# A change to a kernel

A Trainium2 kernel in Tile. Each change is traced through the code before it is run; then its result is given, and at the end why.

## The inputs

From the reference program:

~~~python
D_MODEL = 1024
BATCH = 1
SEQ = 1024
DEPTH = 1
DEC_BATCH = 8
DEC_SEQ = 8
PAST_LEN = 256
PAGE_SIZE = 128
RET_HEADS = 4
RET_DK = 128
RET_DV = 256
RET_QK = RET_HEADS * RET_DK
RET_V = RET_HEADS * RET_DV
RET_CHUNK = 128
ROPE_BASE = 10000.0
POOL_WINDOWS = (2, 4, 8, 16)
POOL_GROUPS = 4
POOL_GDIM = 128
POOL_WIDTH = POOL_GROUPS * POOL_GDIM
POOL_BUF = 15
NSA_HEADS = 8
NSA_KV_HEADS = 2
NSA_GROUP = NSA_HEADS // NSA_KV_HEADS
NSA_DH = 64
NSA_WIDTH = NSA_HEADS * NSA_DH
NSA_KV = NSA_KV_HEADS * NSA_DH
L_CMP = 32
L_SEL = 64
N_SEL = 16
WINDOW = 512
Q_BLOCK = 128
FORCE_SCORE = 1e4
N_BUCKETS = 32
MAX_DIST = 128
EPS = 1e-6
IN_SIZES = (RET_QK, RET_QK, RET_V, RET_V,
            POOL_WIDTH, POOL_WIDTH,
            NSA_WIDTH, NSA_KV, NSA_KV, NSA_KV, NSA_KV, NSA_KV, NSA_KV, 3 * NSA_HEADS, NSA_WIDTH,
            3 * D_MODEL)
D_IN = sum(IN_SIZES)
kernel_name = "hybrid_retention_pool_nsa_decoder_step"
~~~

The reference program's inputs, by name, type and shape:

~~~text
x_prompt: float32 [1, 1024, 1024]
x_sample: float32 [8, 8, 1024]
state_ret: float32 [1, 8, 4, 128, 256]
state_pool: float32 [1, 8, 15, 512]
cache_win: float32 [1, 8, 256, 2, 2, 64]
cache_cmp: float32 [1, 20, 128, 2, 2, 64]
cache_sel: float32 [1, 20, 128, 2, 2, 64]
page_table: int32 [8, 2]
norm_gain: float32 [1, 1024]
w_in: float32 [1, 1024, 8984]
w_pool: float32 [1, 4, 128, 128]
pool_scale: float32 [1, 512]
pe_cmp: float32 [1, 32, 2, 2, 64]
w_ck: float32 [1, 64, 64]
w_cv: float32 [1, 64, 64]
w_br_a: float32 [1, 1024, 1024]
w_br_b: float32 [1, 512, 1024]
w_br_c: float32 [1, 512, 1024]
w_out: float32 [1, 1024, 1024]
rel_bias: float32 [32, 8]
final_gain: float32 [1024]
~~~

## The kernel

This version passes the check below. Parts that the changes do not touch are left out, as marked.

~~~python
import math
from contextlib import ExitStack
import numpy as np
import concourse.bass as bass
import concourse.tile as tile
from concourse import mybir
F32 = mybir.dt.float32
F16 = mybir.dt.float16
BF16 = mybir.dt.bfloat16
I32 = mybir.dt.int32
AF = mybir.ActivationFunctionType
ALU = mybir.AluOpType
PSUM = bass.MemoryType.PSUM
DRAM = bass.MemoryType.DRAM
P = 128
NTOK = 1088
NT = 9
# ... lines 18 to 25 left out
IWS = 1.0 / 64.0
# ... lines 27 to 32 left out
C_NQ = 4096
# ... lines 34 to 41 left out
def shape_constants():
# ... lines 43 to 45 left out
    a4 = np.zeros((P, 4), f32)
# ... lines 47 to 87 left out
class Kern:
# ... lines 89 to 96 left out
    def nm(self, s):
        self.n += 1
        return f"{s}_{self.n}"
    def pool(self, es, name, bufs=1, space=None, side=None):
        kw = {"reuse_waits": "tile"}
        if space is not None:
            kw["space"] = space
        if side is not None:
            kw["side"] = side
        return es.enter_context(self.tc.tile_pool(name=name, bufs=bufs, **kw))
    def run(self):
# ... lines 108 to 110 left out
        with ExitStack() as es:
            self.kvstore(es)
            with ExitStack() as e1:
                self.phase_kv(e1)
            rp = self.pool(right, "gate", side="right")
# ... lines 116 to 123 left out
        with ExitStack() as eo:
            self.smc = self.pool(eo, "smc")
            with ExitStack() as es:
                self.retention(es, self.pool(es, "rps", bufs=1, space=PSUM))
# ... lines 128 to 135 stand in the diff
            self.post(self)
    def wsplit(self, hi, lo, raw):
        nc = self.nc
        nc.scalar.activation(hi, raw, AF.Copy, scale=WS)
        nc.vector.scalar_tensor_tensor(lo, raw, WS, hi, op0=ALU.mult, op1=ALU.subtract)
# ... lines 141 to 153 left out
    def load_t(self, pool, cols, tag, bufs):
        nc = self.nc
        n = sum(x[1] for x in cols)
        hi = pool.tile([P, 8, n], F16, tag=tag + "h", name=self.nm(tag + "h"), bufs=bufs)
        lo = pool.tile([P, 8, n], F16, tag=tag + "l", name=self.nm(tag + "l"), bufs=bufs)
        w = self.d["w_in"][0]
        for k in range(8):
            raw = self.wp.tile([P, 1024], F32, tag="raw", name=self.nm("raw"), bufs=3)
            o = 0
            for c0, m in cols:
                nc.sync.dma_start(raw[:, o:o + m], w[k * P:(k + 1) * P, c0:c0 + m])
                o += m
            self.wsplit(hi[:, k, :], lo[:, k, :], raw[:, :n])
        return hi, lo
    def proj_t(self, out, hi, lo, t, c0, n):
        nc = self.nc
        m = self.tm(t)
        if t == 8:
            return self.cols2(out, self.xh[:, :, 1024:NTOK], self.xl[:, :, 1024:NTOK], hi, lo, c0, n)
        for k in range(8):
            xh = self.xh[:, k, t * P:t * P + m]
            xl = self.xl[:, k, t * P:t * P + m]
            nc.tensor.matmul(out, xh, hi[:, k, c0:c0 + n], start=(k == 0), stop=False)
            nc.tensor.matmul(out, xh, lo[:, k, c0:c0 + n], start=False, stop=False)
            nc.tensor.matmul(out, xl, hi[:, k, c0:c0 + n], start=False, stop=(k == 7))
    def cols2(self, out, xh, xl, hi, lo, c0, n):
        nc = self.nc
        n2 = n // 2
        for k in range(8):
            for a, b, c in ((xh, hi, 0), (xh, lo, 1), (xl, hi, 2)):
                for s in range(2):
                    cs = slice(c0 + s * n2, c0 + s * n2 + n2)
# ... lines 186 to 195 left out
    def evac(self, out, c0, ps, n, m):
        nc = self.nc
        if m == P:
            nc.scalar.activation(out[:, c0:c0 + n], ps[:, :n], AF.Copy, scale=IWS)
            return
        for s in range(2):
            nc.scalar.activation(out[:64, c0 + s * (n // 2):c0 + (s + 1) * (n // 2)], ps[s * 64:s * 64 + 64, :n // 2],
                                 AF.Copy, scale=IWS)
    @staticmethod
    def tm(t):
        return 64 if t == 8 else P
    def setup(self, es):
        nc, d = self.nc, self.d
        self.cp = self.pool(es, "const")
        self.pp = self.pool(es, "persist")
        self.wp = self.pool(es, "wpipe")
# ... lines 212 to 222 stand in the diff
        self.xl = self.pp.tile([P, 8, NTOK], F16, name="xl")
    def norm_tile(self, xp, ps, gain, t):
        nc, d = self.nc, self.d
        m = self.tm(t)
        x = xp.tile([P, 1024], F32, tag="x", name=self.nm("x"), bufs=2)
        src = d["x_sample"].rearrange("b t c -> (b t) c") if t == 8 else d["x_prompt"][0, t * P:(t + 1) * P, :]
# ... lines 229 to 234 stand in the diff
        self.rsqrt(ss[:m, 1:2], ss[:m, 0:1], 1.0 / 1024)
        nc.vector.scalar_tensor_tensor(xs[:m], x[:m], ss[:m, 1:2], gain[:m], op0=ALU.mult, op1=ALU.mult)
        for q in range(2):
            tp = ps.tile([P, 4, P], F32, tag="tk", name=self.nm("tp"), bufs=2)
            for k in range(4):
                kk = q * 4 + k
                nc.tensor.transpose(tp[:, k, :m], xs[:m, kk * P:(kk + 1) * P], self.ident[:m, :m])
            hi = self.xh[:, q * 4:q * 4 + 4, t * P:t * P + m]
            lo = self.xl[:, q * 4:q * 4 + 4, t * P:t * P + m]
            nc.scalar.copy(hi, tp[:, :, :m])
            nc.vector.tensor_tensor(lo, tp[:, :, :m], hi, op=ALU.subtract)
    def rsqrt(self, out, ss, scale):
        nc = self.nc
        m = out.shape[0]
        nc.vector.tensor_scalar(out, ss, scale, 1e-6, op0=ALU.mult, op1=ALU.add)
        nc.gpsimd.tensor_tensor(out, out, self.half[:m], op=ALU.pow)
    def kvstore(self, es):
        self.ac = self.pool(es, "attc")
        ac = self.ac
        self.kst = ac.tile([P, 8, 1024], F16, name="kst")
        self.qst = ac.tile([P, 8, 1024], F16, name="qst")
        self.vst = ac.tile([P, 8, 2, 2, 2, 64], F16, name="vst")
# ... lines 257 to 262 left out
        self.gate = ac.tile([P, 8, 24], F32, name="gate")
# ... lines 264 to 266 left out
        self.kns = pp.tile([P, 8, 64], F16, name="kns")
        self.vns = pp.tile([P, 2, 2, 64], F16, name="vns")
        self.qsts = pp.tile([P, 8, 8, 8], F16, name="qsts")
        self.gates = pp.tile([P, 4, 3], F32, name="gates")
        self.pm = pp.tile([P, 2], F32, name="pm")
# ... lines 272 to 274 left out
    def bias_tables(self, bp, ps):
# ... lines 276 to 283 left out
            pt = ps.tile([8, 512], F32, tag="pj", name=self.nm("bt"), bufs=3)
# ... lines 285 to 291 left out
        nc.vector.tensor_copy(self.idb, self.ident)
        nc.vector.memset(self.lnb, LN_PS)
        cf = bp.tile([P, 8], F32, name="cf", bufs=1)
        nc.sync.dma_start(cf, d["rel_bias"][31:32, :].broadcast_to([P, 8]))
        nc.vector.tensor_scalar(self.cfar, cf, 8.0, None, op0=ALU.mult)
        for c in range(4):
            tr = bp.tile([P, 2, 256], F32, tag="tr", name=self.nm("tr"))
            nc.sync.dma_start(tr, self.bt_ap(Y0 - 127 + 2 * c * NY, [[1, P], [NY, 2], [1, 256]]))
            nc.gpsimd.tensor_copy(self.tnear[:, 2 * c:2 * c + 2], tr[:, :, ::-1])
        nc.vector.tensor_copy(self.tcmp[:, :, 0:22], self.cfar[:, :, None].to_broadcast([P, 8, 22]))
        nc.vector.memset(self.tcmp[:, :, 32:60], NEG)
        tcr = bp.tile([P, 8, 10], F32, name="tcr", bufs=1)
        with nc.allow_non_contiguous_dma(reason="bias of compressed keys"):
# ... lines 305 to 307 left out
    def cmp_weights(self, bp, ps):
        nc, d = self.nc, self.d
        pe = bp.tile([32, 256], F32, name="pe", bufs=1)
        nc.sync.dma_start(pe, d["pe_cmp"][0].rearrange("l a g d -> l (a g d)"))
        pt = ps.tile([P, 2], F32, tag="cm", name="pmps")
        for a in range(2):
            nc.tensor.matmul(pt[:, a:a + 1], pe[:, a * P:(a + 1) * P], self.a4[:32, 0:1], start=True, stop=True)
        nc.vector.tensor_copy(self.pm, pt)
        for g in range(2):
            for r in range(2):
                nc.sync.dma_start(self.wckd[g * 64:(g + 1) * 64, r, :], d["w_ck"][0])
            nc.sync.dma_start(self.wcvd[g * 64:(g + 1) * 64, :], d["w_cv"][0])
    def bt_ap(self, off, ap):
        b = self.btab[:, :]
        return bass.AP(tensor=b.tensor, offset=b.offset + off, ap=ap)
    def phase_kv(self, es):
        nc, d = self.nc, self.d
        wk = self.pool(es, "kvw")
        kp = self.pool(es, "kvp", bufs=2)
        bp = self.pool(es, "bp", bufs=2, side="right")
        ps = self.pool(es, "kps", bufs=1, space=PSUM)
        gain = kp.tile([P, 1024], F32, name="gain", bufs=1)
# ... lines 330 to 441 stand in the diff
        for g in range(2):
            gr = slice(g * 64, g * 64 + 64)
            kc = ps.tile([P, 32], F32, tag="kc", name=self.nm("kc"))
            nc.tensor.matmul(kc, self.wckd[gr].rearrange("p a c -> p (a c)"), cmt[gr, 0, :], start=True, stop=True)
            nc.scalar.copy(self.kcst[:, g, 0, :], kc)
            nc.vector.tensor_tensor(self.kcst[:, g, 1, :], kc, self.kcst[:, g, 0, :], op=ALU.subtract)
            vc = ps.tile([P, 64], F32, tag="kc", name=self.nm("vc"))
            nc.tensor.matmul(vc, cmr[gr].rearrange("p a c -> p (a c)"), self.wcvd[gr], start=True, stop=True)
            for r in range(4):
# ... lines 451 to 456 stand in the diff
        for i in range(8):
            for g in range(2):
                for r in range(4):
# ... lines 460 to 479 left out
    def cmp_attention(self, i, sp, ps):
        nc = self.nc
        rows = slice(i * P, i * P + P)
        s = ps.tile([P, 8, 32], F32, tag="s", name=self.nm("sc"), bufs=3)
        for h in range(8):
            for hl in range(2):
                nc.tensor.matmul(s[:, h, :], self.qst[:, h, rows], self.kcst[:, h // 4, hl, :],
# ... lines 487 to 489 left out
        nc.vector.tensor_tensor(sc, s, self.tcmp[:, :, r0:r0 + 32], op=ALU.add)
# ... lines 491 to 493 left out
        nc.vector.tensor_tensor(sc, sc, st[:, 0, :, None].to_broadcast([P, 8, 32]), op=ALU.subtract)
        nc.scalar.activation(sc, sc, AF.Exp, bias=self.lnb, scale=0.125)
# ... lines 496 to 515 left out
        nc.vector.tensor_tensor(out, tmp, gate, op=ALU.mult)
    def head_scores(self, i, g, r, sp, ps):
# ... lines 518 to 529 left out
        for br in range(2):
# ... lines 531 to 536 left out
        for br in range(2):
# ... lines 538 to 548 left out
        for c in range(nfs):
# ... lines 550 to 554 left out
            src, dst = (2, 4)[c], 0 if c == nfs - 1 else 4
            self.far(s[:, 512 * c:512 * c + n], pf[:, :n], cf, st[:, src:src + 1], st[:, dst:dst + 1])
        nm = sp.tile([P, 2], F32, tag="nm", name=self.nm("nm"), bufs=4)
# ... lines 558 to 561 left out
        s, nm = sc
# ... lines 563 to 566 left out
        for br in range(2):
# ... lines 568 to 588 left out
    def head_norm(self, i, g, o, l, oc, sp):
# ... lines 590 to 593 left out
        f = l[:, 2].rearrange("p b h -> p (b h)")[:, :, None].to_broadcast([P, 8, 64])
        nc.vector.tensor_tensor(ob.rearrange("p b h c -> p (b h) c"), o.rearrange("p b h c -> p (b h) c"), f,
                                op=ALU.mult)
        nc.gpsimd.tensor_tensor(ob[:, 0], ob[:, 0], oc[:, 4 * g:4 * g + 4, :], op=ALU.add)
        nc.gpsimd.tensor_tensor(ob[:, 0], ob[:, 0], ob[:, 1], op=ALU.add)
        return ob
    def head_out(self, i, g, ob, sp, ps):
        nc = self.nc
        tp = ps.tile([P, 2, P], F32, tag="tr", name=self.nm("to"), bufs=2)
        for jj in range(2):
            nc.tensor.transpose(tp[:, jj, :], ob[:, 0, 2 * jj:2 * jj + 2, :].rearrange("p h c -> p (h c)"), self.ident)
        self.gated(self.gc, slice(2 * g, 2 * g + 2), slice(2 * i, 2 * i + 2), tp, sp)
    def gated(self, dst, js, cs, src, pool):
        nc = self.nc
        nj, ncs = js.stop - js.start, cs.stop - cs.start
        f = dst.rearrange("p j s a c -> p j s (a c)").bitcast(F32)[:, js, cs, :]
# ... lines 610 to 613 left out
        nc.scalar.copy(dst[:, js, cs, 0, :], tv)
        nc.vector.tensor_tensor(dst[:, js, cs, 1, :], tv, dst[:, js, cs, 0, :], op=ALU.subtract)
# ... lines 616 to 619 left out
    def silu_c(self, sp, dst, c0, nj, ps):
        nc = self.nc
        for j in range(nj):
            hi, lo = self.load_c(self.d["w_in"][0][:, c0 + j * P:c0 + j * P + P])
            for s0, n in KSEG:
                pj = ps.tile([P, 512], F32, tag="pj", name=self.nm("pj"), bufs=2)
                self.proj_c(pj[:, :n], hi, lo, s0, n)
                th = sp.tile([P, 384], F32, tag="th", name=self.nm("th"), bufs=1)
                nc.scalar.activation(th[:, :n], pj[:, :n], AF.Tanh, scale=1.0 / 128)
                u = sp.tile([P, 384], F32, tag="tu", name=self.nm("tu"), bufs=1)
                nc.scalar.copy(u[:, :n], pj[:, :n])
                o = dst[:, j, s0 // 64:(s0 + n) // 64, :].rearrange("p s c -> p (s c)")
                nc.gpsimd.tensor_tensor(o, th[:, :n], u[:, :n], op=ALU.mult)
# ... lines 633 to 640 stand in the diff
        idx = sc.tile([P, 16], I32, name="idx")
        self.sidx = idx
        nc.gpsimd.iota(idx, pattern=[[0, 16]], base=0, channel_multiplier=1)
        nc.vector.scalar_tensor_tensor(idx, ptab, 128, idx, op0=ALU.mult, op1=ALU.add)
        yield
# ... lines 646 to 651 left out
        with nc.allow_non_contiguous_dma(reason="bias rows by head and token"):
            for b in range(2):
                pr = slice(b * 64, b * 64 + 64)
                nc.sync.dma_start(tr[pr, 0:256], self.bt_ap(Y0 + 1, [[NY, 8], [1, 8], [1, 256]]))
                nc.sync.dma_start(tr[pr, 256:264], self.bt_ap(Y0 - 7, [[NY, 8], [1, 8], [1, 8]]))
                for h in range(8):
                    pr2 = slice(b * 64 + h * 8, b * 64 + h * 8 + 8)
                    nc.sync.dma_start(tr[pr2, 264:272], self.bt_ap(Y0 + 1 + h * NY, [[1, 8], [32, 8]]))
                yield
        nc.vector.tensor_copy(tcs, tr[:, 0:256][:, ::-1])
        for b in range(2):
            pr = slice(b * 64, b * 64 + 64)
            for tt in range(4):
                c0 = (2 * tt + b) * 8
                nc.vector.tensor_copy(tnw[pr, tt, c0:c0 + 8], tr[pr, 256:264][:, ::-1])
                nc.vector.tensor_copy(tcc[pr, tt, c0:c0 + 8], tr[pr, 264:272][:, ::-1])
            yield
        cmts = rp.tile([P, 2, 64], F32, name="cmts", bufs=1)
        raws = {}
        for c in range(17):
# ... lines 672 to 674 left out
            if c:
                raw = raws.pop(c - 1)
                cm = ps.tile([P, 2, 4], F32, tag="sa", name=self.nm("cms"), bufs=2)
                for a in range(2):
                    nc.tensor.matmul(cm[:, a], raw[:, a * P:(a + 1) * P], self.a4, start=True, stop=True)
                for a in range(2):
                    nc.vector.tensor_scalar(cmts[:, a, 4 * c - 4:4 * c], cm[:, a], self.pm[:, a:a + 1], None,
                                            op0=ALU.add)
            yield
        self.kcs = kcs = sc.tile([P, 2, 2, 64], F16, name="kcs")
        self.vcs = vcs = sc.tile([64, 2, 2, 64], F16, name="vcs")
        for g in range(2):
            gr = slice(g * 64, g * 64 + 64)
            kc = ps.tile([P, 64], F32, tag="sa", name=self.nm("kc"), bufs=2)
            nc.tensor.matmul(kc, self.wckd[gr].rearrange("p a c -> p (a c)"), cmts[gr, 0, :], start=True, stop=True)
            nc.scalar.copy(kcs[:, g, 0, :], kc)
            nc.vector.tensor_tensor(kcs[:, g, 1, :], kc, kcs[:, g, 0, :], op=ALU.subtract)
            vc = ps.tile([64, 64], F32, tag="sa", name=self.nm("vc"), bufs=2)
            nc.tensor.matmul(vc, cmts[gr, 1, :], self.wcvd[gr], start=True, stop=True)
            nc.scalar.copy(vcs[:, g, 0, :], vc)
            nc.vector.tensor_tensor(vcs[:, g, 1, :], vc, vcs[:, g, 0, :], op=ALU.subtract)
            yield
    def gather(self, out, name, c):
# ... lines 698 to 706 stand in the diff
            raws = []
            for b in range(2):
                bb = 2 * tt + b
                raw = sp.tile([P, 2, 2, 256], F32, tag="sraw", name=self.nm("sraw"), bufs=3)
                for pg in range(2):
                    self.gather(raw[:, pg, 0, :], "cache_sel", bb * 2 + pg)
                nc.gpsimd.dma_start(raw[:, :, 1, :], d["cache_win"][0, bb].rearrange("(q p) a g c -> p q (a g c)", p=P))
# ... lines 714 to 716 left out
            for b in range(2):
                kd = sp.tile([P, 2, 2, 2, 2, 2, 64], F16, tag="skd", name=self.nm("skd"))
                for pg in range(2):
                    for br in range(2):
                        kin = raws[b][:, pg, br, 0:128].rearrange("p (g c) -> p g c", c=64)
                        kin = kin[:, :, None, :].to_broadcast([P, 2, 2, 64])
                        nc.scalar.copy(kd[:, pg, br, :, 0], kin)
                        nc.vector.tensor_tensor(kd[:, pg, br, :, 1], kin, kd[:, pg, br, :, 0], op=ALU.subtract)
                vin = raws[b][:, :, :, 128:256].rearrange("p q r (g c) -> p (q r) g c", c=64)
                vo = vs[:, b].rearrange("p q r g a c -> p (q r) g a c")
                nc.scalar.copy(vo[:, :, :, 0], vin)
                nc.vector.tensor_tensor(vo[:, :, :, 1], vin, vo[:, :, :, 0], op=ALU.subtract)
                for br in range(2):
                    tk = ps.tile([P, 8, P], F16, tag="sa", name=self.nm("stk"), bufs=2)
                    for c in range(8):
                        g, hl, pg = c // 4, (c // 2) % 2, c % 2
                        nc.tensor.transpose(tk[:, c, :], kd[:, pg, br, g, hl].rearrange("p a c -> p (a c)"),
                                            self.id16)
                    o = ks[:, b, br].rearrange("p g a k -> p (g a k)")
                    i = tk.rearrange("p a k -> p (a k)")
                    if br:
                        nc.scalar.copy(o, i)
# ... lines 739 to 742 left out
            for b in range(2):
                for g in range(2):
                    r = slice(32 * (2 * b + g), 32 * (2 * b + g) + 32)
# ... lines 746 to 759 left out
            for br in range(2):
                nc.vector.tensor_tensor_reduce(out=s[:, br * 256:br * 256 + 256], in0=s1[:, br], in1=tcs, scale=1.0,
                                               scalar=LOW, op0=ALU.add, op1=ALU.max, accum_out=st[:, br:br + 1])
                nc.vector.tensor_tensor_reduce(out=s[:, 512 + br * 64:576 + br * 64], in0=s2[:, br], in1=tnw[:, tt],
                                               scale=1.0, scalar=st[:, br:br + 1], op0=ALU.add, op1=ALU.max,
# ... lines 765 to 780 left out
            for c in range(4):
                nc.tensor.transpose(ta[:, c, :], s[:, c * P:(c + 1) * P], self.ident)
            tb = ps.tile([P, 2, P], F32, tag="st", name=self.nm("tb"), bufs=1)
            nc.tensor.transpose(tb[:, 0, :], s[:, 512:640], self.ident)
            nc.tensor.transpose(tb[:64, 1, :], s[:, 640:704], self.ident)
            ph = sp.tile([P, 6, P], F16, tag="sph", name=self.nm("sph"))
            pl = sp.tile([P, 6, P], F16, tag="spl", name=self.nm("spl"))
            for dst, src in ((slice(0, 4), ta), (slice(4, 5), tb[:, 0:1])):
                nc.scalar.copy(ph[:, dst], src)
                nc.vector.tensor_tensor(pl[:, dst], src, ph[:, dst], op=ALU.subtract)
            nc.scalar.copy(ph[:64, 5], tb[:64, 1])
            nc.vector.tensor_tensor(pl[:64, 5], tb[:64, 1], ph[:64, 5], op=ALU.subtract)
            o = ps.tile([P, 2, 64], F32, tag="sb", name=self.nm("so"), bufs=2)
            for b in range(2):
                for g in range(2):
                    r = slice(32 * (2 * b + g), 32 * (2 * b + g) + 32)
                    tp = (0, r.start)
                    rhs = [vs[:, b, c % 2, c // 2, g] for c in range(4)] + [self.vns[:, g], vcs[:, g]]
# ... lines 799 to 806 left out
            nc.vector.tensor_reduce(oc[:, 0, :], o.rearrange("p a c -> p c a"), axis=mybir.AxisListType.X, op=ALU.add)
            nc.vector.tensor_copy(oc[:, 1, :], oc[:, 0, :])
            to = ps.tile([P, 2, 8, 8], F32, tag="st", name=self.nm("sto"), bufs=1)
            nc.tensor.transpose(to.rearrange("p b h t -> p (b h t)"), oc.rearrange("p a c -> p (a c)"), self.ident)
            for b in range(2):
                c0 = (2 * tt + b) * 8
                for par in range(2):
                    pr = slice(par * 64, par * 64 + 64)
                    nc.vector.scalar_tensor_tensor(gt[pr, :, c0:c0 + 8], to[pr, b, par:8:2, :], 1.0 / 128,
                                                   self.gcf()[pr, :, 16, c0:c0 + 8], op0=ALU.mult, op1=ALU.mult)
        nc.scalar.copy(self.gc[:, :, 16, 0, :], gt)
# ... lines 818 to 825 stand in the diff
        nc.sync.dma_start(rope[:, 0:8], d["c_rope"][0:1024].rearrange("(t p) a c -> p t a c", p=P))
        nc.sync.dma_start(rope[:64, 8], d["c_rope"][1024:1088])
        mt = rc.tile([P, 4, P], F32, name="mt")
        nc.sync.dma_start(mt, d["c_mt"])
# ... lines 830 to 843 left out
        load = lambda h: self.load_t(rw, [(C_RET + h * P, P), (512 + h * P, P), (1024 + h * 256, 256)], "rw", 2)
# ... lines 845 to 848 left out
        for n in range(len(steps) + 1):
            if n < len(steps):
                h, t = steps[n]
                zs[n] = ps.tile([P, 512], F32, tag="pj", name=self.nm("z"), bufs=2)
                self.proj_t(zs[n], *w[h], t, 0, 512)
                if t == 2 and h < 3:
                    w[h + 1] = load(h + 1)
            if n:
# ... lines 857 to 863 left out
                next(prep, None)
        self.wpu = self.load_c(self.d["w_in"][0][:, C_PU:C_PU + P])
        self.ret_out(rp, ps, *late)
    def ret_tile(self, rp, ps, h, t, z, env):
# ... lines 868 to 894 left out
        qh = rp.tile([P, 2, P], F16, tag="qh", name=self.nm("qh"))
        ql = rp.tile([P, 2, P], F16, tag="ql", name=self.nm("ql"))
# ... lines 897 to 907 left out
        kh = rp.tile([P, P], F16, tag="kh", name=self.nm("kh"))
        kl = rp.tile([P, P], F16, tag="kl", name=self.nm("kl"))
        tail = rv[:m, k, 1, h:h + 1]
        nc.scalar.activation(kh[:m], rot[:m, 1], AF.Copy, scale=tail)
        nc.vector.scalar_tensor_tensor(kl[:m], rot[:m, 1], tail, kh[:m], op0=ALU.mult, op1=ALU.subtract)
        o = ps.tile([P, 256], F32, tag="sb", name=self.nm("ro"), bufs=2)
        self.mm3(o[:m], (ah[:m, :m], al[:m, :m]), (vh[:m], vl[:m]), True, t == 0)
        if t < 8:
            if t:
                self.mm3(o, (qh[:, 0, :], ql[:, 0, :]), state[1:], False, True)
            self.rstate = self.ret_state(rp, ps, h, t, state, (kh, kl), (vh, vl), float(np.exp(128 * lg[h])))
        else:
            self.ret_sample(rp, ps, h, o, qm, qh, ql, (kh, kl), (vh, vl), seq16, float(np.exp(8 * lg[h])))
# ... lines 921 to 923 left out
        nc.scalar.copy(ob[:m], o[:m])
        nc.vector.tensor_scalar(st[:m, 1:2], st[:m, 0:1], c2[:m, k, h:h + 1], 1e-6, op0=ALU.mult, op1=ALU.add)
# ... lines 926 to 928 left out
    def ret_out(self, rp, ps, h, t, ob, st):
        nc = self.nc
        m = self.tm(t)
        nc.vector.tensor_scalar(ob[:m], ob[:m], st[:m, 2:3], None, op0=ALU.mult)
        to = ps.tile([P, 2, P], F32, tag="tr", name=self.nm("rto"), bufs=2)
        for a in range(2):
            nc.tensor.transpose(to[:, a, :m], ob[:m, a * P:(a + 1) * P], self.ident[:m, :m])
        self.gated(self.ga, slice(2 * h, 2 * h + 2), slice(2 * t, 2 * t + m // 64), to[:, :, :m], rp)
# ... lines 937 to 941 left out
    def ret_state(self, rp, ps, h, t, state, k, v, gd):
        nc = self.nc
        pu = ps.tile([P, 256], F32, tag="sb", name=self.nm("ru"), bufs=2)
        self.mm3(pu, k, v, True, True)
        s = rp.tile([P, 256], F32, tag="S", name=self.nm("S"))
        if state is None:
            nc.vector.tensor_copy(s, pu)
# ... lines 949 to 955 stand in the diff
        nc.scalar.copy(sh, s)
        nc.vector.tensor_tensor(sl, s, sh, op=ALU.subtract)
        return s, sh, sl
    def ret_sample(self, rp, ps, h, o, qm, qh, ql, k, v, seq16, g8):
        nc, d = self.nc, self.d
        for a, q in ((0, qh), (1, ql)):
# ... lines 962 to 964 left out
        for a in range(2):
            nc.vector.tensor_tensor(km[:, a], k[a][:64, None, :].to_broadcast([64, 8, P]),
                                    seq16[:, :, None].to_broadcast([64, 8, P]), op=ALU.mult)
        for c in range(4):
# ... lines 969 to 972 left out
            nc.scalar.copy(sh, s0)
            nc.vector.tensor_tensor(sl, s0, sh, op=ALU.subtract)
            for b in range(2):
                bb = 2 * c + b
                r = slice(bb * 64, bb * 64 + 64)
# ... lines 978 to 983 left out
            nc.vector.scalar_tensor_tensor(sn, s0, g8, pu, op0=ALU.mult, op1=ALU.add)
            nc.gpsimd.dma_start(d["o_ret_s"][0, 2 * c:2 * c + 2, h].rearrange("b k e -> k b e"), sn)
    def pooling(self, es, ps):
        nc, d = self.nc, self.d
        bp = self.pool(es, "plc")
        wp = self.pool(es, "plw", bufs=2)
        wpl = bp.tile([P, 4, P], F32, name="wpl")
        nc.sync.dma_start(wpl, d["w_pool"][0].rearrange("g c e -> c g e"))
        psc = bp.tile([P, 4], F32, name="psc")
        with nc.allow_non_contiguous_dma(reason="512 scales by channel"):
            nc.sync.dma_start(psc, d["pool_scale"][0].rearrange("(g e) -> e g", e=P))
        nc.vector.tensor_scalar(psc, psc, 1.0 / 128, None, op0=ALU.mult)
        pcnt = bp.tile([P, 4, 16], F32, name="pcnt")
        nc.sync.dma_start(pcnt, d["c_pcnt"])
        sb = bp.tile([120, 512], F32, name="sb")
        nc.sync.dma_start(sb, d["state_pool"][0].rearrange("b s c -> (b s) c"))
        op = bp.tile([15, 512], F32, name="op")
        os_ = bp.tile([120, 512], F32, name="os")
        dds = {}
# ... lines 1003 to 1008 stand in the diff
        nc.sync.dma_start(d["o_pool_s"][0].rearrange("b s c -> (b s) c"), os_)
    def pool_sums(self, g, wp, ps, pcnt, sb, op, os_):
        nc, d = self.nc, self.d
# ... lines 1012 to 1016 left out
        for s0, n in KSEG:
            pj = ps.tile([P, 512], F32, tag="pj", name=self.nm("pj"), bufs=2)
            self.proj_c(pj[:, :n], hi, lo, s0, n)
            m = min(n, 1024 - s0)
            nc.scalar.activation(ue[:, 16 + s0:16 + s0 + m], pj[:, :m], AF.Copy, scale=IWS)
            if m < n:
                nc.scalar.activation(us[:, :, 15:23], pj[:, m:n].rearrange("p (b t) -> p b t", t=8), AF.Copy,
                                     scale=IWS)
        tb = ps.tile([P, P], F32, tag="pl", name=self.nm("ptb"), bufs=1)
        nc.tensor.transpose(tb[:, :120], sb[:, g * P:(g + 1) * P], self.ident[:120, :120])
# ... lines 1027 to 1031 left out
        nc.tensor.transpose(t1[:120], tl[:, :120], self.ident)
        nc.vector.tensor_copy(os_[:, g * P:(g + 1) * P], t1[:120])
        t2 = ps.tile([P, P], F32, tag="pl", name=self.nm("pt2"), bufs=1)
        nc.tensor.transpose(t2[:15], tl[:, 120:135], self.ident)
        nc.vector.tensor_copy(op[:, g * P:(g + 1) * P], t2[:15])
        cur, curs, sh = ue, us, 1
        while sh < w:
# ... lines 1039 to 1041 left out
            nc.vector.tensor_tensor(nx[:, a:], cur[:, a:], cur[:, a - sh:1040 - sh], op=ALU.add)
            nc.vector.tensor_tensor(nxs[:, :, a:], curs[:, :, a:], curs[:, :, a - sh:23 - sh], op=ALU.add)
# ... lines 1044 to 1052 left out
    def pool_gate(self, g, wp, ps, wpl, psc, dd):
        nc, d = self.nc, self.d
        hi, lo = self.load_c(d["w_in"][0][:, C_PG + g * P:C_PG + g * P + P])
        for s0, n in KSEG:
            pj = ps.tile([P, 512], F32, tag="pj", name=self.nm("pj"), bufs=2)
# ... lines 1058 to 1069 left out
    def output(self, es, right):
        nc, d = self.nc, self.d
        mp = self.pool(es, "mrg")
        ps = self.pool(es, "ops", bufs=1, space=PSUM)
# ... lines 1074 to 1078 left out
        with ExitStack() as e:
            wk = self.pool(e, "mwk", bufs=2)
            for j in range(8):
# ... lines 1082 to 1084 left out
                for br in range(3):
# ... lines 1086 to 1094 left out
                    for si, (s0, n) in enumerate(KSEG):
# ... lines 1096 to 1099 left out
                        pb = ps.tile([P, 512], F32, tag="pb", name=self.nm("pb"), bufs=4)
# ... lines 1101 to 1106 left out
                        dst = acc[si] if br == 0 else sg
# ... lines 1108 to 1123 left out
        nc.sync.dma_start(gain, bass.AP(tensor=fg.tensor, offset=fg.offset, ap=[[0, P], [1, 1024]]))
        xsamp = d["x_sample"].rearrange("b t c -> (b t) c")
        ysamp = d["o_y_s"].rearrange("b t c -> (b t) c")
        for t in range(NT):
            m = self.tm(t)
            rows = slice(t * P, t * P + P)
# ... lines 1130 to 1152 left out
            for q in range(2):
# ... lines 1154 to 1156 left out
                dst = ysamp[:, cq] if t == 8 else d["o_y_p"][0, rows, cq]
# ... lines 1158 to 1184 left out
~~~

## The check

Each version is built for the chip and then run in the instruction-level simulator with its race detector on. The run must end, and the outputs must be finite and agree with the reference within bounds. A version can fail by a data race, a semaphore race, a deadlock, NaN or inf, wrong values, a read of memory that it has not written, or a refusal by the build. The simulator fills memory that was never written with NaN and refuses most reads of bytes that still belong to an earlier tile. Tile gives a tile its slot at its first write; tiles of one tag take their slots in the order in which the code first writes them, while other ready work may be reordered; a deadlock over slots is found when the kernel is built. The race detector takes semaphore waits and drains, with what follows from them, as order. Queue order serves between TensorE's matmuls and transposes, except in the row-tile case below; on another engine it does not order a compute instruction's write after an earlier compute instruction's read, whatever the distance. It also counts as data races, when nothing orders them, two engines on one PSUM bank and 32-partition quadrant, reads included; two matmuls from different row tiles of one tiling mode into one bank and quadrant; and two Pool instructions in which different Q7 cores both read or both write the same 16 partitions, the cores being counted from each operand's start partition. A wait on an engine's compute instruction covers its earlier compute instructions. Most reads of SBUF or PSUM bytes last written under another tensor's name are refused, padding included.

## Change 1, to the kernel above

~~~diff
--- before.py
+++ after.py
@@ -128,8 +128,11 @@
             self.gb = self.pool(right, "gbp", side="right").tile([P, 4, 17, 2, 64], F16, name="gb")
             with ExitStack() as es:
                 ps = self.pool(es, "sps", bufs=1, space=PSUM)
-                self.sample_attention(es, ps)
-                self.pooling(es, ps)
+                sp = self.pool(es, "smp", bufs=1)
+                pool = self.pooling(es, ps)
+                next(pool)
+                self.sample_attention(sp, ps)
+                next(pool, None)
         with ExitStack() as es:
             self.output(es, right)
         if self.post:
@@ -212,11 +215,8 @@
         self.dr = self.pool(es, "scratch", space=DRAM)
         cp = self.cp
         self.ident = cp.tile([P, P], F32, name="ident")
-        nc.sync.dma_start(self.ident, d["c_ident"])
         self.id16 = cp.tile([P, P], F16, name="id16")
-        nc.vector.tensor_copy(self.id16, self.ident)
         self.a4 = cp.tile([P, 4], F32, name="a4")
-        nc.sync.dma_start(self.a4, d["c_a4"])
         self.half = cp.tile([P, 1], F32, name="half")
         nc.vector.memset(self.half, -0.5)
         self.xh = self.pp.tile([P, 8, NTOK], F16, name="xh")
@@ -229,6 +229,9 @@
         nc.sync.dma_start(x[:m], src)
         if t == 0:
             nc.sync.dma_start(gain, d["norm_gain"].broadcast_to([P, 1024]))
+            nc.sync.dma_start(self.ident, d["c_ident"])
+            nc.sync.dma_start(self.a4, d["c_a4"])
+            nc.vector.tensor_copy(self.id16, self.ident)
         xs = xp.tile([P, 1024], F32, tag="xs", name=self.nm("xs"), bufs=2)
         ss = xp.tile([P, 2], F32, tag="ss", name=self.nm("ss"), bufs=2)
         nc.scalar.activation(xs[:m], x[:m], AF.Square, accum_out=ss[:m, 0:1])
@@ -330,112 +333,19 @@
         self.norm_tile(kp, ps, gain, 0)
         kh, kl = self.load_t(wk, [(C_KV, 792)], "kv", 1)
         self.norm_tile(kp, ps, gain, 1)
-        qh, ql = self.load_t(wk, [(C_NQ, 512)], "nq", 1)
         cmt = kp.tile([P, 2, 32], F32, name="cmt", bufs=1)
-        od = d
-        for t in range(NT):
-            m = self.tm(t)
+        for t in range(NT + 1):
             if t + 2 < NT:
                 self.norm_tile(kp, ps, gain, t + 2)
-            kvz = kp.tile([P, 792], F32, tag="kvz", name=self.nm("kvz"), bufs=2)
-            pa = ps.tile([P, 512], F32, tag="pj", name=self.nm("pj"), bufs=3)
-            self.proj_t(pa, kh, kl, t, 0, 512)
-            self.evac(kvz, 0, pa, 512, m)
-            pb = ps.tile([P, 512], F32, tag="pj", name=self.nm("pj"), bufs=3)
-            self.proj_t(pb[:, :280], kh, kl, t, 512, 280)
-            self.evac(kvz, 512, pb, 280, m)
-            pq = ps.tile([P, 512], F32, tag="pj", name=self.nm("pj"), bufs=3)
-            self.proj_t(pq, qh, ql, t, 0, 512)
-            qs = kp.tile([P, 8, 2, 64], F16, tag="qs", name=self.nm("qs"))
-            if t < 8:
-                pqv = pq.rearrange("p (h c) -> p h c", c=64)
-                nc.scalar.activation(qs[:, :, 0, :], pqv, AF.Copy, scale=IWS)
-                nc.vector.scalar_tensor_tensor(qs[:, :, 1, :], pqv, IWS, qs[:, :, 0, :], op0=ALU.mult,
-                                               op1=ALU.subtract)
+            if t < NT:
+                self.kv_tile(kp, bp, ps, kh, kl, cmt, t)
+            if t == 0:
+                qh, ql = self.load_t(wk, [(C_NQ, 512)], "nq", 1)
+                self.cmp_weights(bp, ps)
             else:
-                qz = kp.tile([P, 1024], F32, tag="x", name="qz", bufs=2)[:64, :512]
-                self.evac(qz, 0, pq, 512, m)
-                qz = qz.rearrange("p (h c) -> p h c", c=64)
-                nc.scalar.copy(qs[:64, :, 0, :], qz)
-                nc.vector.tensor_tensor(qs[:64, :, 1, :], qz, qs[:64, :, 0, :], op=ALU.subtract)
-            if t == 0:
-                self.cmp_weights(bp, ps)
+                self.q_tile(kp, ps, qh, ql, t - 1)
             if t == 3:
                 self.bias_tables(bp, ps)
-            rows = slice(t * P, (t + 1) * P)
-            if t < 8:
-                dst = lambda n, r: od[n][0, 0, r].rearrange("s a g c -> s (a g c)")
-                nc.gpsimd.dma_start(dst("o_cmp_p", rows), kvz[:, 0:256])
-                nc.gpsimd.dma_start(dst("o_sel_p", rows), kvz[:, 256:512])
-                if t >= 4:
-                    nc.gpsimd.dma_start(dst("o_win_p", slice(t * P - 512, t * P - 384)), kvz[:, 512:768])
-            else:
-                dst = lambda n: od[n][0].rearrange("b s a g c -> (b s) (a g c)")
-                nc.gpsimd.dma_start(dst("o_cmp_s"), kvz[:64, 0:256])
-                nc.gpsimd.dma_start(dst("o_sel_s"), kvz[:64, 256:512])
-                for b in range(8):
-                    nc.gpsimd.dma_start(od["o_win_s"][0, b, 256:264].rearrange("s a g c -> s (a g c)"),
-                                      kvz[b * 8:b * 8 + 8, 512:768])
-            kd = kp.tile([P, 2, 2, 2, 2, 64], F16, tag="kd", name=self.nm("kd"))
-            for br in range(2):
-                kin = kvz[:m, 256 + 256 * br:384 + 256 * br].rearrange("p (g c) -> p g c", c=64)
-                kin = kin[:, :, None, :].to_broadcast([m, 2, 2, 64])
-                nc.scalar.copy(kd[:m, br, :, 0], kin)
-                nc.vector.tensor_tensor(kd[:m, br, :, 1], kin, kd[:m, br, :, 0], op=ALU.subtract)
-            tk = ps.tile([P, 8, P], F16, tag="tk", name=self.nm("tk"), bufs=2)
-            for c in range(8):
-                nc.tensor.transpose(tk[:, c, :m], kd[:m, c // 4, (c // 2) % 2, c % 2].rearrange("p a c -> p (a c)"),
-                                    self.id16[:m, :m])
-            if t < 8:
-                nc.vector.tensor_copy(self.kst[:, :, rows], tk)
-            else:
-                nc.vector.tensor_copy(self.kns, tk[:, :, :64])
-            tq = ps.tile([P, 8, P], F16, tag="tk", name=self.nm("tq"), bufs=2)
-            for h in range(8):
-                nc.tensor.transpose(tq[:, h, :m], qs[:m, h].rearrange("p a c -> p (a c)"), self.id16[:m, :m])
-            if t < 8:
-                nc.scalar.copy(self.qst[:, :, rows], tq)
-            else:
-                nc.scalar.copy(self.qsts.rearrange("p b h t -> p h b t"),
-                               tq[:, :, :64].rearrange("p h (b t) -> p h b t", t=8))
-            if t < 8:
-                for br in range(2):
-                    vin = kvz[:, 384 + 256 * br:512 + 256 * br].rearrange("p (g c) -> p g c", c=64)
-                    nc.scalar.copy(self.vst[:, t, br, :, 0], vin)
-                    nc.vector.tensor_tensor(self.vst[:, t, br, :, 1], vin, self.vst[:, t, br, :, 0], op=ALU.subtract)
-            else:
-                for br in range(2):
-                    vin = kvz[:64, 384 + 256 * br:512 + 256 * br].rearrange("p (g c) -> p g c", c=64)
-                    vo = self.vns[br * 64:br * 64 + 64]
-                    vt = kp.tile([64, 2, 2, 64], F16, tag="vt", name=self.nm("vt"))
-                    nc.scalar.copy(vt[:, :, 0], vin)
-                    nc.vector.tensor_tensor(vt[:, :, 1], vin, vt[:, :, 0], op=ALU.subtract)
-                    nc.vector.tensor_copy(vo, vt)
-            ge = kp.tile([P, 24], F32, tag="ge", name=self.nm("ge"))
-            nc.scalar.activation(ge[:m], kvz[:m, 768:792], AF.Exp, scale=-1.0)
-            nc.vector.tensor_scalar(ge[:m], ge[:m], 1.0, None, op0=ALU.add)
-            if t < 8:
-                nc.vector.reciprocal(self.gate[:, t, :], ge)
-                cmps = ps.tile([P, 2, 4], F32, tag="cm", name=self.nm("cm"))
-                for a in range(2):
-                    nc.tensor.matmul(cmps[:, a, :], kvz[:, a * P:(a + 1) * P], self.a4, start=True, stop=True)
-                for a in range(2):
-                    nc.vector.tensor_scalar(cmt[:, a, 4 * t:4 * t + 4], cmps[:, a, :], self.pm[:, a:a + 1], None,
-                                            op0=ALU.add)
-            else:
-                gs = kp.tile([64, 24], F32, name="gs", bufs=1)
-                nc.vector.reciprocal(gs, ge[:64])
-                gsd = self.dr.tile([64, 24], F32, name="gsd")
-                nc.sync.dma_start(gsd, gs)
-                g0 = gsd[:, :]
-                with nc.allow_non_contiguous_dma(reason="gates by (head, token) rows"):
-                    for tt in range(4):
-                        for b in range(2):
-                            for br in range(3):
-                                nc.sync.dma_start(
-                                    self.gates[b * 64:b * 64 + 64, tt, br:br + 1],
-                                    bass.AP(tensor=g0.tensor, offset=g0.offset + (2 * tt + b) * 8 * 24 + br * 8,
-                                            ap=[[1, 8], [24, 8], [1, 1]]))
         nc.vector.memset(self.vbd, 0.0)
         cmr = kp.tile([P, 4, 32], F32, name="cmr", bufs=1)
         nc.vector.tensor_copy(cmr, cmt[:, 1:2, :].to_broadcast([P, 4, 32]))
@@ -451,6 +361,108 @@
                 rr = slice(r * 32, r * 32 + 32)
                 nc.scalar.copy(self.vbd[rr, g, 0, r, :], vc[rr])
                 nc.vector.tensor_tensor(self.vbd[rr, g, 1, r, :], vc[rr], self.vbd[rr, g, 0, r, :], op=ALU.subtract)
+    def kv_tile(self, kp, bp, ps, kh, kl, cmt, t):
+        nc, od = self.nc, self.d
+        m = self.tm(t)
+        kvz = kp.tile([P, 792], F32, tag="kvz", name=self.nm("kvz"), bufs=2)
+        pa = ps.tile([P, 512], F32, tag="pj", name=self.nm("pj"), bufs=3)
+        self.proj_t(pa, kh, kl, t, 0, 512)
+        self.evac(kvz, 0, pa, 512, m)
+        pb = ps.tile([P, 512], F32, tag="pj", name=self.nm("pj"), bufs=3)
+        self.proj_t(pb[:, :280], kh, kl, t, 512, 280)
+        self.evac(kvz, 512, pb, 280, m)
+        rows = slice(t * P, (t + 1) * P)
+        if t < 8:
+            dst = lambda n, r: od[n][0, 0, r].rearrange("s a g c -> s (a g c)")
+            nc.gpsimd.dma_start(dst("o_cmp_p", rows), kvz[:, 0:256])
+            nc.gpsimd.dma_start(dst("o_sel_p", rows), kvz[:, 256:512])
+            if t >= 4:
+                nc.gpsimd.dma_start(dst("o_win_p", slice(t * P - 512, t * P - 384)), kvz[:, 512:768])
+        else:
+            dst = lambda n: od[n][0].rearrange("b s a g c -> (b s) (a g c)")
+            nc.gpsimd.dma_start(dst("o_cmp_s"), kvz[:64, 0:256])
+            nc.gpsimd.dma_start(dst("o_sel_s"), kvz[:64, 256:512])
+            for b in range(8):
+                nc.gpsimd.dma_start(od["o_win_s"][0, b, 256:264].rearrange("s a g c -> s (a g c)"),
+                                  kvz[b * 8:b * 8 + 8, 512:768])
+        kd = kp.tile([P, 2, 2, 2, 2, 64], F16, tag="kd", name=self.nm("kd"))
+        for br in range(2):
+            kin = kvz[:m, 256 + 256 * br:384 + 256 * br].rearrange("p (g c) -> p g c", c=64)
+            kin = kin[:, :, None, :].to_broadcast([m, 2, 2, 64])
+            nc.scalar.copy(kd[:m, br, :, 0], kin)
+            nc.vector.tensor_tensor(kd[:m, br, :, 1], kin, kd[:m, br, :, 0], op=ALU.subtract)
+        tk = ps.tile([P, 8, P], F16, tag="tk", name=self.nm("tk"), bufs=2)
+        for c in range(8):
+            nc.tensor.transpose(tk[:, c, :m], kd[:m, c // 4, (c // 2) % 2, c % 2].rearrange("p a c -> p (a c)"),
+                                self.id16[:m, :m])
+        if t < 8:
+            nc.vector.tensor_copy(self.kst[:, :, rows], tk)
+        else:
+            nc.vector.tensor_copy(self.kns, tk[:, :, :64])
+        if t < 8:
+            for br in range(2):
+                vin = kvz[:, 384 + 256 * br:512 + 256 * br].rearrange("p (g c) -> p g c", c=64)
+                nc.scalar.copy(self.vst[:, t, br, :, 0], vin)
+                nc.vector.tensor_tensor(self.vst[:, t, br, :, 1], vin, self.vst[:, t, br, :, 0], op=ALU.subtract)
+        else:
+            for br in range(2):
+                vin = kvz[:64, 384 + 256 * br:512 + 256 * br].rearrange("p (g c) -> p g c", c=64)
+                vo = self.vns[br * 64:br * 64 + 64]
+                vt = kp.tile([64, 2, 2, 64], F16, tag="vt", name=self.nm("vt"))
+                nc.scalar.copy(vt[:, :, 0], vin)
+                nc.vector.tensor_tensor(vt[:, :, 1], vin, vt[:, :, 0], op=ALU.subtract)
+                nc.vector.tensor_copy(vo, vt)
+        ge = kp.tile([P, 24], F32, tag="ge", name=self.nm("ge"))
+        nc.scalar.activation(ge[:m], kvz[:m, 768:792], AF.Exp, scale=-1.0)
+        nc.vector.tensor_scalar(ge[:m], ge[:m], 1.0, None, op0=ALU.add)
+        if t < 8:
+            nc.vector.reciprocal(self.gate[:, t, :], ge)
+            cmps = ps.tile([P, 2, 4], F32, tag="cm", name=self.nm("cm"))
+            for a in range(2):
+                nc.tensor.matmul(cmps[:, a, :], kvz[:, a * P:(a + 1) * P], self.a4, start=True, stop=True)
+            for a in range(2):
+                nc.vector.tensor_scalar(cmt[:, a, 4 * t:4 * t + 4], cmps[:, a, :], self.pm[:, a:a + 1], None,
+                                        op0=ALU.add)
+        else:
+            gs = kp.tile([64, 24], F32, name="gs", bufs=1)
+            nc.vector.reciprocal(gs, ge[:64])
+            gsd = self.dr.tile([64, 24], F32, name="gsd")
+            nc.sync.dma_start(gsd, gs)
+            g0 = gsd[:, :]
+            with nc.allow_non_contiguous_dma(reason="gates by (head, token) rows"):
+                for tt in range(4):
+                    for b in range(2):
+                        for br in range(3):
+                            nc.sync.dma_start(
+                                self.gates[b * 64:b * 64 + 64, tt, br:br + 1],
+                                bass.AP(tensor=g0.tensor, offset=g0.offset + (2 * tt + b) * 8 * 24 + br * 8,
+                                        ap=[[1, 8], [24, 8], [1, 1]]))
+    def q_tile(self, kp, ps, qh, ql, t):
+        nc = self.nc
+        m = self.tm(t)
+        rows = slice(t * P, (t + 1) * P)
+        pq = ps.tile([P, 512], F32, tag="pj", name=self.nm("pj"), bufs=3)
+        self.proj_t(pq, qh, ql, t, 0, 512)
+        qs = kp.tile([P, 8, 2, 64], F16, tag="qs", name=self.nm("qs"))
+        if t < 8:
+            pqv = pq.rearrange("p (h c) -> p h c", c=64)
+            nc.scalar.activation(qs[:, :, 0, :], pqv, AF.Copy, scale=IWS)
+            nc.vector.scalar_tensor_tensor(qs[:, :, 1, :], pqv, IWS, qs[:, :, 0, :], op0=ALU.mult,
+                                           op1=ALU.subtract)
+        else:
+            qz = kp.tile([P, 1024], F32, tag="x", name="qz", bufs=2)[:64, :512]
+            self.evac(qz, 0, pq, 512, m)
+            qz = qz.rearrange("p (h c) -> p h c", c=64)
+            nc.scalar.copy(qs[:64, :, 0, :], qz)
+            nc.vector.tensor_tensor(qs[:64, :, 1, :], qz, qs[:64, :, 0, :], op=ALU.subtract)
+        tq = ps.tile([P, 8, P], F16, tag="tk", name=self.nm("tq"), bufs=2)
+        for h in range(8):
+            nc.tensor.transpose(tq[:, h, :m], qs[:m, h].rearrange("p a c -> p (a c)"), self.id16[:m, :m])
+        if t < 8:
+            nc.scalar.copy(self.qst[:, :, rows], tq)
+        else:
+            nc.scalar.copy(self.qsts.rearrange("p b h t -> p h b t"),
+                           tq[:, :, :64].rearrange("p h (b t) -> p h b t", t=8))
     def prompt_attention(self, sp, ps):
         nc = self.nc
         prev = out = None
@@ -633,8 +645,6 @@
                 nc.gpsimd.tensor_tensor(o, o, u[:, :n], op=ALU.add)
     def sample_prep(self, rp, ps):
         nc, d, sc = self.nc, self.d, self.smc
-        nc.gpsimd.dma_start(d["o_win_s"][0, :, 0:256].rearrange("b s a g c -> b s (a g c)"),
-                            d["cache_win"][0].rearrange("b s a g c -> b s (a g c)"))
         ptab = rp.tile([P, 16], I32, name="ptab", bufs=1)
         pt = d["page_table"]
         nc.sync.dma_start(ptab, bass.AP(tensor=pt.tensor, offset=pt.offset, ap=[[0, P], [1, 16]]))
@@ -698,9 +708,10 @@
         rows = self.d[name][0].rearrange("n p a g c -> (n p) (a g c)")
         self.nc.gpsimd.indirect_dma_start(out=out, out_offset=None, in_=rows,
                                           in_offset=bass.IndirectOffsetOnAxis(ap=self.sidx[:, c:c + 1], axis=0))
-    def sample_attention(self, es, ps):
+    def sample_attention(self, sp, ps):
         nc, d = self.nc, self.d
-        sp = self.pool(es, "smp", bufs=1)
+        nc.sync.dma_start(d["o_win_s"][0, :, 0:256].rearrange("b s a g c -> b s (a g c)"),
+                          d["cache_win"][0].rearrange("b s a g c -> b s (a g c)"))
         tcs, tnw, tcc, kcs, vcs = self.tcs, self.tnw, self.tcc, self.kcs, self.vcs
         gt = sp.tile([P, 4, 64], F32, name="sgt")
         for tt in range(4):
@@ -818,8 +829,8 @@
         nc.vector.tensor_tensor(self.gc[:, :, 16, 1, :], gt, self.gc[:, :, 16, 0, :], op=ALU.subtract)
     def retention(self, es, ps):
         nc, d = self.nc, self.d
+        rw = self.pool(es, "rw")
         rc = self.pool(es, "rc")
-        rw = self.pool(es, "rw")
         rp = self.pool(es, "rp", bufs=2)
         lg = np.log1p(-np.exp2(-5.0 - np.arange(4)))
         rope = rc.tile([P, 9, 2, P], F32, name="rope")
@@ -949,7 +960,7 @@
         else:
             nc.vector.scalar_tensor_tensor(s, state[0], gd, pu, op0=ALU.mult, op1=ALU.add)
         if t == 7:
-            nc.gpsimd.dma_start(self.d["o_ret_p"][0, 0, h], s)
+            nc.sync.dma_start(self.d["o_ret_p"][0, 0, h], s)
             return None
         sh = rp.tile([P, 256], F16, tag="Sh", name=self.nm("Sh"))
         sl = rp.tile([P, 256], F16, tag="Sl", name=self.nm("Sl"))
@@ -1003,6 +1014,8 @@
         for q in range(5):
             if q < 4:
                 dds[q] = self.pool_sums(q, wp, ps, pcnt, sb, op, os_)
+            if q == 0:
+                yield
             if q:
                 self.pool_gate(q - 1, wp, ps, wpl, psc, dds.pop(q - 1))
         nc.sync.dma_start(d["o_pool_p"][0, 0], op)
~~~

### Trace

1. The diff, hunk by hunk.
 - `run`: pool `smp` opens first, `pooling` is stepped with `next`, and `sample_attention(sp, ps)` runs between its two halves.
 - `setup`: the loads of `ident` and `a4` and the copy into `id16` leave.
 - `norm_tile`: the same three writes arrive under `if t == 0`.
 - `phase_kv`: the loop runs to `NT + 1`; the body becomes `kv_tile` and `q_tile`; the `nq` load and `cmp_weights` follow the first `kv_tile`. Tags `pj`, `tk`, `cm`, `kvz`, `qs`, `x`; tiles `cmt`, `pm`.
 - `sample_prep` and `sample_attention`: the DRAM copy into `o_win_s` moves from the gpsimd queue to the sync queue, and later.
 - `retention`: `rw` opens before `rc`.
 - `ret_state`: the store of `o_ret_p` moves to sync.
 - `pooling`: a `yield` after `pool_sums(0, ...)`.

2. The generator. Does every part of `pooling` still run? The first `next(pool)` opens `plc` and `plw`, loads the constants, and enters q = 0: `dds[0] = self.pool_sums(0, ...)`, then yields. `next(pool, None)` resumes at q = 0, where `if q:` is false. Then q = 1 does sums 1 and gate 0, q = 3 does sums 3 and gate 2, and q = 4 does gate 3 only. The two final stores follow, the generator ends, and the default `None` absorbs the end. All four groups are covered, and each `dds.pop(q - 1)` finds its entry.

3. Pools in that phase. Does the new order need more space? Before, `smp`, `plc` and `plw` all entered the same `es` and were open together at the end. They still are, in the same order, so the sum is unchanged. The PSUM tags come from one pool `sps` with the same buffer counts. `dds[0]` now lives across `sample_attention`, which does not allocate from `plw`, so no slot wait can form a cycle there.

4. The constants. Does anything read `ident`, `id16` or `a4` before `norm_tile(..., 0)`? In `phase_kv` the first call after the `gain` tile is `self.norm_tile(kp, ps, gain, 0)`. In it the loads stand before the transposes that read `self.ident[:m, :m]`. `id16` is first read in the transposes of `kv_tile(0)`, and `a4` in its `cmps` matmuls or in `cmp_weights`, all later. Some lines of `kvstore` are left out; its printed ones only allocate. The `t == 0` branch is reached once from the calls with 0, 1 and `t + 2`. This closes on the call order.

5. The loop's trips.
 - t = 0: `norm_tile(2)`, `kv_tile(0)`, load of `nq`, `cmp_weights`.
 - t = 1: `norm_tile(3)`, `kv_tile(1)`, `q_tile(0)`.
 - t = 3: `norm_tile(5)`, `kv_tile(3)`, `q_tile(2)`, `bias_tables`.
 - t = 8: no norm, `kv_tile(8)`, `q_tile(7)`.
 - t = 9: `q_tile(8)` only.

 Queries 0 to 8 are each done once, with `xh` and `xl` of their tile written at least two trips before. `qh, ql` are bound at t = 0, before the first `q_tile`. In `q_tile(8)` the tile `qz` takes tag `x` of two buffers, whose last norm user was tile 8, long finished. The `pj` tiles are evacuated within their own helper, so three slots rotate without a cycle.

6. The position of `cmp_weights`. In the code before, trip 0 ran `if t == 0:` / `self.cmp_weights(bp, ps)` after the query evacuation and ahead of the block that computes `cmps`. `cmp_weights` holds `nc.vector.tensor_copy(self.pm, pt)`. Which instruction reads `pm`, and is it now behind that copy? `kv_tile` contains, for `t < 8`, `nc.vector.tensor_scalar(cmt[:, a, 4 * t:4 * t + 4], cmps[:, a, :], self.pm[:, a:a + 1], None,` with an add. With t = 0 and a = 0 this reads `self.pm[:, 0:1]`, then with a = 1 `self.pm[:, 1:2]`.

7. Who wrote those bytes? `self.kv_tile(kp, bp, ps, kh, kl, cmt, t)` is called first in trip 0, and `self.cmp_weights(bp, ps)` only after it returns. The argument `bp` is passed to `kv_tile`, but the printed body never uses it; no call to `cmp_weights` stands inside. `pm` is allocated in `kvstore` by `self.pm = pp.tile([P, 2], F32, name="pm")`, which gives neither bytes nor a slot. Its only printed write is the copy in `cmp_weights`. Three lines after the allocation are left out, so an initial write there cannot be excluded by sight; even a constant put there would not be the positional term, and `cmt[:, :, 0:4]` would be wrong.

8. Could scheduling move the write ahead of the read? The dependencies follow the order in which the code issues the accesses: the read comes first, so the copy is a write after a read and must wait for it. Reordering of ready work can therefore not rescue the value. From t = 1 on `pm` is in place, so only the four compressed keys and values of tile 0 are affected. Those feed `cmr`, `kcst` and `vbd`, hence the prompt attention, if execution got that far.

9. The same tag `cm` in PSUM: `cmps` of trip 0 is now first written before `pmps`. It is read by the two adds and then free, and `pmps` follows. With one buffer that order holds no cycle.

10. The DMAs. The copy into `o_win_s` writes rows 0:256 of each batch, while `kv_tile(8)` writes 256:264, so the bytes are disjoint. The sync copy casts nothing and moves long contiguous runs, and the Trainium skill's DMA page restricts only casts and accumulation to the gpsimd path. The store of `o_ret_p` is fp32 from `s`, a tile written just before, so Tile orders it by semaphore on either queue.

11. `rw` before `rc`: both enter the same `es`, so their addresses change. `rw` opens before its first use in `load`, and the sum of the two is the same.

12. Weighing. The generator, the moved constants, the queues and the pool order all close. The read of `self.pm` in `kv_tile(0)` ahead of its only printed writer is met on every schedule, early in the first phase. The bytes in question were never written, so the first failure forecast is a read of unwritten memory. NaN in `cmt` would be the later form of the same fault.

Verdict before the run: it reads memory that it has not written, or goes out of bounds (chance of passing: 3 in 100).

### Result

The version read memory that it had not written, or went out of bounds.

~~~text
RuntimeError: Attempt to read data for sbuf tensor pm_92 (id: 28) accessed memory that's uninitialized
~~~

## Trying a fix

Steps 6 to 8 found this: the message's `pm_92` is the tile named `pm`, read by `kv_tile(0)`. The printed write in `cmp_weights` must precede that call. Placing it before the loop keeps the split and the later `nq` load; `norm_tile(..., 0)` has already issued `a4`.

~~~diff
--- before.py
+++ after.py
@@ -335,4 +335,5 @@
         self.norm_tile(kp, ps, gain, 1)
         cmt = kp.tile([P, 2, 32], F32, name="cmt", bufs=1)
+        self.cmp_weights(bp, ps)
         for t in range(NT + 1):
             if t + 2 < NT:
@@ -342,5 +343,4 @@
             if t == 0:
                 qh, ql = self.load_t(wk, [(C_NQ, 512)], "nq", 1)
-                self.cmp_weights(bp, ps)
             else:
                 self.q_tile(kp, ps, qh, ql, t - 1)
~~~

The copy into `pm` is now issued ahead of both adds of trip 0, so each read waits for it. `pmps` again takes the single `cm` buffer before `cmps`, as in the passing kernel, and no tile is added. The remaining risk is a second fault that the early stop hid, in the split pooling phase, the `o_win_s` copy on sync or the new pool addresses; their printed lines close, so that risk is moderate. Chance of passing: 85 in 100.

The patched version passed the check.

The run confirms that computing `pm` before the loop removes the uninitialized read, and that the rest of change 1 then passes together; no run tested a hunk alone, and the patched version was not run on a chip. The patch cures the fault. It gives up only the change's late place for `cmp_weights`, behind `kv_tile(0)`. Inside trip 0, directly before `kv_tile`, would also do.

## Why change 1 failed

The deciding rule is that a VectorE instruction's read of bytes never written is refused, a failure that the check lists; Tile takes dependencies in the code's issue order. Before the change, the call under `if t == 0:` stood above the `cmps` block in the loop body, which protected the read. A chip would be harmed too (not run): it would add whatever the slot held, instead of the positional term, to `cmt[:, :, 0:4]`, from which the first four compressed keys and values of the prompt attention are computed.

The trace in hindsight. Steps 6 to 8 decided it. The message settles the doubt of step 7 about the left-out lines after the allocation: no write there served the read. Step 4 also rested partly on left-out lines of `kvstore`. The patched version leaves the other hunks of change 1 in place, so the closings of steps 2 to 5, 10 and 11 agree with a simulator pass. The order of step 9 is undone by the patch, which writes `pmps` before `cmps` again, so that pass does not test it; the failing version did get through the build, where a deadlock over slots is found.

To carry over. When a loop body is split into helper functions, check for each one-time setup call in the first trip that it still comes before the first helper that reads what it writes; a tile's allocation gives no bytes.
